# A change to a kernel

A Trainium2 kernel in raw Bass. Each change is traced through the code before it is run; then its result is given, and at the end why.

## The inputs

From the reference program:

~~~python
D_MODEL = 1024
BATCH = 1
SEQ = 512
DEPTH = 1
CHUNK = 64
N_MEM = 256
EPS = 1e-6
A_HEADS = 16
A_KV_HEADS = 2
A_HEAD_DIM = 64
A_GROUP = A_HEADS // A_KV_HEADS
WINDOW = 128
WIN_CHUNKS = WINDOW // CHUNK
KEY_SPAN = WIN_CHUNKS * CHUNK
REL_BUCKETS = 32
REL_MAX_DIST = WINDOW
X_HEADS = 4
X_HEAD_DIM = 128
POOL_WINDOWS = (2, 4, 8, 16)
POOL_GROUPS = len(POOL_WINDOWS)
POOL_GROUP_DIM = 128
POOL_WIDTH = POOL_GROUPS * POOL_GROUP_DIM
N_BRANCH = 3
D_FF = -(-8 * D_MODEL // 768) * 256
A_Q = A_HEADS * A_HEAD_DIM
A_KV = A_KV_HEADS * A_HEAD_DIM
X_Q = X_HEADS * X_HEAD_DIM
IN_COLS = A_Q + 2 * A_KV + X_Q + POOL_WIDTH + N_BRANCH * D_MODEL
kernel_name = "hybrid_swa_sink_pool_memxattn_block"
_drawn_inputs = setup_inputs
def setup_inputs(seed: int = 0) -> dict:
    key = jax.random.key(seed)
    ks = jax.random.split(key, 24)
    f32 = jnp.float32
    def nrm(k, shape, fan_in):
        return jax.random.normal(k, shape, f32) * (fan_in ** -0.5)
    def gain(k, shape):
        return jnp.ones(shape, f32) + 0.02 * jax.random.normal(k, shape, f32)
    L = DEPTH
    return {
        "x": jax.random.normal(ks[0], (BATCH, SEQ, D_MODEL), f32),
        "mem": jax.random.normal(ks[1], (BATCH, N_MEM, D_MODEL), f32),
        "norm_mix_pre": gain(ks[2], (L, D_MODEL)),
        "norm_mix_post": gain(ks[3], (L, D_MODEL)),
        "norm_mem": gain(ks[4], (L, D_MODEL)),
        "w_in": nrm(ks[5], (L, D_MODEL, IN_COLS), D_MODEL),
        "rel_bias": 0.1 * jax.random.normal(ks[6], (REL_BUCKETS, A_HEADS), f32),
        "attn_sinks": 0.5 * jax.random.normal(ks[7], (L, A_HEADS), f32),
        "w_mem_kv": nrm(ks[8], (L, D_MODEL, 2 * X_Q), D_MODEL),
        "w_pool_map": nrm(ks[9], (L, POOL_GROUPS, POOL_GROUP_DIM, POOL_GROUP_DIM), POOL_GROUP_DIM),
        "pool_scale": gain(ks[10], (L, POOL_WIDTH)),
        "w_branch_a": nrm(ks[11], (L, A_Q, D_MODEL), A_Q),
        "w_branch_x": nrm(ks[12], (L, X_Q, D_MODEL), X_Q),
        "w_branch_p": nrm(ks[13], (L, POOL_WIDTH, D_MODEL), POOL_WIDTH),
        "w_out": nrm(ks[14], (L, D_MODEL, D_MODEL), D_MODEL),
        "norm_ffn_pre": gain(ks[15], (L, D_MODEL)),
        "norm_ffn_post": gain(ks[16], (L, D_MODEL)),
        "w_ffn_gate": nrm(ks[17], (L, D_MODEL, D_FF), D_MODEL),
        "w_ffn_up": nrm(ks[18], (L, D_MODEL, D_FF), D_MODEL),
        "w_ffn_down": nrm(ks[19], (L, D_FF, D_MODEL), D_FF),
    }
def setup_inputs(seed=0):
    import zlib
    import numpy as np
    out = dict(_drawn_inputs(seed))
    spreads = {}
    factors = {'norm_mix_pre': 3.073,
     'norm_mix_post': 3.653,
     'norm_mem': 8.0,
     'rel_bias': 14.997,
     'attn_sinks': 64.0,
     'pool_scale': 9.841,
     'norm_ffn_pre': 3.447,
     'norm_ffn_post': 51.976}
    for name, (base, spread) in spreads.items():
        noise = np.random.default_rng([zlib.crc32(name.encode()), seed]).standard_normal(out[name].shape)
        drawn = base * np.exp(spread * noise) if base else spread * noise
        out[name] = __import__('jax').numpy.asarray(drawn.astype(out[name].dtype))
    for name, factor in factors.items():
        out[name] = (out[name] * factor).astype(out[name].dtype)
    return out
~~~

## The kernel

This version passes the check below. Parts that the changes do not touch are left out, as marked.

~~~python
import math
from contextlib import ExitStack
import numpy as np
import concourse.bass as bass
from concourse import mybir
F32 = mybir.dt.float32
F32R = mybir.dt.float32r
BF16 = mybir.dt.bfloat16
ALU = mybir.AluOpType
ACT = mybir.ActivationFunctionType
AX_X = mybir.AxisListType.X
P = 128
SEQ, D, N_MEM = 512, 1024, 256
TT, MT, KT = SEQ // P, N_MEM // P, D // P
CHUNK = 64
NC_ = SEQ // CHUNK
A_HEADS, HD, GROUPS = 16, 64, 2
KEYS = 2 * CHUNK
X_HEADS = 4
# ... lines 20 to 24 left out
A_SCALE = float(HD) ** -0.5
X_SCALE = float(P) ** -0.5
REL_BUCKETS = 32
K_COL = A_HEADS * HD
V_COL = K_COL + P
# ... lines 30 to 37 stand in the diff
DOWN_ORDER = (0, 3, 2, 1)
PAIRS = FT // 2 - 1
OPS = 7
# ... lines 41 to 78 left out
    for c, at in ((1, n - 2), (0, n - 6)):
# ... lines 80 to 84 left out
def encoder_block(nc, x, mem_t, g_mix_pre, g_mix_post, g_mem, w_in, rel_bias, sinks, w_mem_kv, w_pool_map,
# ... lines 86 to 89 left out
    tiles = [t for s in steps for t in s]
    tile_no = {t: n for n, t in enumerate(tiles)}
    step_end = np.cumsum([len(s) for s in steps]).tolist()
    at_stream = {g: n for n, g in enumerate(stream)}
    UNIT0 = steps.index([("q", 5)])
    copied_kinds = ("mem", "k", "v", "q", "qx", "pin", "gate")
    copied_no, merged_no = {}, {}
# ... lines 97 to 104 left out
    def sb(name, kb, shape, dt=F32):
        return nc.alloc_sbuf_tensor_at(name, shape, dt, offset=BASE + int(kb * KB))
    raw = [sb(f"raw{i}", 8 * i, [P, 2, 1024]) for i in range(2)]
    narrow_at = [16, 24, 32, 196]
    w_hi = [sb(f"w_hi{i}", a, [P, 8, P], F32R) for i, a in enumerate(narrow_at)]
    w_lo = [sb(f"w_lo{i}", a + 4, [P, 8, P], F32R) for i, a in enumerate(narrow_at)]
    hT_hi, hT_lo = sb("hT_hi", 40, [P, KT, SEQ], F32R), sb("hT_lo", 56, [P, KT, SEQ], F32R)
    memT_hi, memT_lo = sb("memT_hi", 72, [P, KT, N_MEM], F32R), sb("memT_lo", 80, [P, KT, N_MEM], F32R)
    gates = sb("gates", 72, [P, 12, SEQ])
    k_dup = sb("k_dup", 96, [P, GROUPS, CHUNK + SEQ])
    v_c = sb("v_c", 100.5, [P, NC_, P])
# ... lines 116 to 123 stand in the diff
    oa_hi, oa_lo = sb("oa_hi", 128, [P, 8, SEQ], F32R), sb("oa_lo", 144, [P, 8, SEQ], F32R)
    x_in = sb("x_in", 128, [P, TT, D])
    memT_in = sb("memT_in", 144, [P, KT, N_MEM])
    square0 = sb("square0", 152, [P, D])
    mem_sq = sb("mem_sq", 160, [P, KT, N_MEM])
    diag = sb("diag", 168, [P, MT, P])
    q = sb("q", 160, [P, 4, NC_, 2, CHUNK])
    ox_hi, ox_lo = sb("ox_hi", 160, [P, 4, SEQ], F32R), sb("ox_lo", 168, [P, 4, SEQ], F32R)
    op_hi, op_lo = sb("op_hi", 176, [P, 4, SEQ], F32R), sb("op_lo", 184, [P, 4, SEQ], F32R)
# ... lines 133 to 136 left out
    qx = sb("qx", 192, [P, X_HEADS, SEQ])
    mk = sb("mk", 200, [P, X_HEADS, N_MEM])
# ... lines 139 to 147 left out
        h2[b] = [sb(f"{b}_{part}", 148 + 8 * i + 4 * m, [P, 4, 2 * P], F32R) for m, part in enumerate(("hi", "lo"))]
    for i, b in enumerate(("T1", "T2", "T3", "T4")):
        h2[b] = [sb(f"{b}_{part}", 40 + 8 * i + 4 * m, [P, 4, 2 * P], F32R) for m, part in enumerate(("hi", "lo"))]
# ... lines 151 to 155 left out
    sums = [sb("sum_odd", 180, [P, 4, 2 * P]), sb("sum_even", 184, [P, 4, 2 * P])]
    op_at = [72, 76, 80, 16, 20, 24, 28]
    op_slot = [[sb(f"op{i}_{part}", a, [P, 4, 2 * P], F32R) for a, part in zip(at, ("hi", "lo"))]
               for i, at in enumerate(((72, 76), (80, 192), (16, 20), (24, 28)))]
# ... lines 160 to 172 left out
    ident = sb("ident", 206, [P, P])
    ones = sb("ones", 196, [P, P])
    small_at = [206.5]
    def small(name, shape):
        t = sb(name, small_at[0], shape)
        small_at[0] += 32 * math.ceil(4 * int(np.prod(shape[1:])) / 32) / KB
        return t
    sink = small("sink", [P, GROUPS, 4])
    scale_p = small("scale_p", [P, 4])
    inv_count = small("inv_count", [P, PAD])
    minus_half, warm = small("minus_half", [P, 1]), small("warm", [P, 1])
    inv_d, g_mem_c = small("inv_d", [P, 1]), small("g_mem_c", [P, KT])
    g_pre_c = small("g_pre_c", [P, KT])
# ... lines 186 to 197 stand in the diff
    norm_parts = [1] * NORM_MIX + [2, 1] * TT + [2] * TT
    norm_part = [sum(norm_parts[:n]) for n in range(len(norm_parts))]
    with ExitStack() as ctx:
        pair = [ctx.enter_context(nc.psum_tensor(f"pair{i}", [P, 2, SEQ], F32)) for i in range(4)]
        def bk(i):
# ... lines 203 to 209 stand in the diff
        early_in = sem("early_in")
        mem_loaded = [sem(f"mem_loaded{i}") for i in range(2)]
# ... lines 212 to 225 left out
        tile_full, tile_copied, tile_merged = sem("tile_full"), sem("tile_copied"), sem("tile_merged")
        scores_full, scores_read, neg_max_ready, exps_done = (sem(n) for n in ("scores_full", "scores_read", "neg_max_ready", "exps_done"))
        probs_ready, probs_turned, probsT_ready = (sem(n) for n in ("probs_ready", "probs_turned", "probsT_ready"))
        o_full, o_hi_done, o_split = sem("o_full"), sem("o_hi_done"), sem("o_split")
# ... lines 230 to 280 left out
        def wait_split_free(eng, s):
            kind, n = stream[s]
            if kind == "step" and n >= 3:
                eng.wait_ge(tile_full, step_end[n - 3])
            elif kind == "out" and n < 4:
                eng.wait_ge(tile_full, tile_no[("gate", 23)] + 1)
            elif kind == "out":
                eng.wait_ge(tile_full, len(tiles))
                eng.wait_ge(mrg_split, KT)
            elif kind == "ffn" and n < 3:
                eng.wait_ge(tile_full, len(tiles))
# ... lines 292 to 304 left out
        def split_hi(eng, s):
# ... lines 306 to 310 left out
            eng.activation(split_at(s)[0], raw_view(s), ACT.Copy).then_inc(weights_hi, 1)
        def split_lo(eng, s):
            eng.wait_ge(weights_hi, s + 1)
            hi, lo = split_at(s)
            eng.tensor_tensor(lo, raw_view(s), hi.bitcast(F32), ALU.subtract).then_inc(weights_split, 1)
        def stream_upto(step):
# ... lines 317 to 332 stand in the diff
            return v.rearrange("p (j q) -> p j q", j=4)
        E_X = KT
# ... lines 335 to 356 left out
        def _(sp):
            chunks = len(stream) // 2
            def load_half(c, h, signal):
                src, dst = chunk_halves(stream[2 * c])[h], raw_of(c)[:, h, :]
                if len(src.shape) == 3:
                    dst = dst.rearrange("p (k n) -> p k n", k=4)
                sp.dma_start(dst, src).then_inc(signal, 16)
# ... lines 364 to 384 left out
            sp.dma_start(scale_p[:, :], pool_scale).then_inc(smalls_loaded, 16)
# ... lines 386 to 390 left out
            for i in range(4 * GROUPS):
# ... lines 392 to 395 left out
                g, pr = divmod(i, 4)
# ... lines 397 to 447 left out
        def _(pool):
# ... lines 449 to 458 left out
            pool.memset(vT[:, 0:CHUNK], 0.0).then_inc(pads_ready, 1)
            pool.wait_ge(consts_ready, PAD + 2)
            chain = [1]
            def link(ins):
                chain[0] += 1
                ins.then_inc(pool_chain, 1)
                pool.wait_ge(pool_chain, chain[0])
# ... lines 466 to 476 left out
            pool.wait_ge(tile_merged, merged_no[("mem_sum", 0)])
# ... lines 478 to 484 left out
            for g, w in enumerate(POOL_WINDOWS):
                src = pooled[g % 2]
                pool.wait_ge(tile_copied, copied_no[("pin", g)])
                if g >= 1:
                    pool.wait_ge(tile_full, tile_no[("map", g - 1)] + 1)
# ... lines 490 to 497 left out
                pool.tensor_tensor(diff[:, PAD:], diff[:, PAD:], src[:, PAD:], ALU.subtract).then_inc(pool_diff_ready, 1)
# ... lines 499 to 502 left out
            for t in (1, 2):
                pool.wait_ge(turned_split, E_V + 2 * t + 2)
                for h in range(2):
                    b = f"B{h + 1}{t // 2 + 1}"
                    pool.tensor_tensor(plain[b][:, :, P * (t % 2):P * (t % 2) + P], h2_at(t, h, True).bitcast(F32),
                                       h2_at(t, h, False).bitcast(F32), ALU.add).then_inc(plain_ready, 1)
# ... lines 509 to 513 left out
        def _(act):
# ... lines 515 to 518 left out
            def mean_square(src, n, scratch, h=0):
                c = norm_part[n] + h
                act.activation(scratch, src, ACT.Square, scale=1.0 / math.sqrt(D),
                               accum_out=part_meansq[:, c:c + 1]).then_inc(squares_summed, 1)
                act.wait_ge(squares_summed, c + 1)
            def turn_hi(e):
                act.wait_ge(rows_turned, e + 1)
# ... lines 526 to 550 stand in the diff
                act.activation(o_at(u, True), o_psum(u), ACT.Copy).then_inc(o_hi_done, 1)
# ... lines 552 to 558 stand in the diff
                    act.activation(dst, src[:, 0:N_MEM], ACT.Copy).then_inc(tile_copied, 1)
                elif kind == "k":
                    act.wait_ge(pads_ready, 2)
                    for g in range(GROUPS):
                        for half in range(2):
                            ins = act.activation(k_dup[64 * half:64 * half + 64, g, CHUNK:],
                                                 src[64 * g:64 * g + 64, :], ACT.Copy)
                    ins.then_inc(tile_copied, 1)
                elif kind == "v":
                    act.activation(vT[:, CHUNK:], src, ACT.Copy).then_inc(tile_copied, 1)
                elif kind == "q":
                    act.activation(q[:, i // 2, :, i % 2, :], src.rearrange("p (c t) -> p c t", c=NC_), ACT.Copy)\
                        .then_inc(tile_copied, 1)
                elif kind == "qx":
                    act.activation(qx[:, i, :], src, ACT.Copy).then_inc(tile_copied, 1)
                elif kind == "pin":
# ... lines 575 to 577 left out
                    act.activation(pooled[i % 2][:, PAD:], src, ACT.Copy).then_inc(tile_copied, 1)
                elif kind == "gate":
                    if i >= 12:
                        act.wait_ge(mrg_split, 2 * (i // 6) - 2)
                    act.activation(gates[:, i % 12, :], src, ACT.Copy).then_inc(tile_copied, 1)
                elif kind == "map":
                    act.activation(op_hi[:, i, :], src, ACT.Copy, scale=scale_p[:, i:i + 1]).then_inc(map_hi_done, 1)
            def sigmoids(j):
                for b in range(3):
                    i = 6 * (j // 2) + 2 * b + j % 2
                    act.wait_ge(tile_copied, copied_no[("gate", i)])
                    v = gates[:, i % 12, :]
                    act.activation(v, v, ACT.Sigmoid).then_inc(sigmoid_ready, 1)
            def merged_hi(j):
                act.wait_ge(mixed_ready, j + 1)
                act.activation(mrg_hi[:, j, :], mixed[j % 2][:, :], ACT.Copy).then_inc(mrg_hi_done, 1)
# ... lines 594 to 598 left out
            for h, (loaded, n, done_hi) in enumerate(((half_in, 16, half_hi), (raw_in[0], 16, weights_hi))):
                act.wait_ge(mem_loaded[h], 16)
                for k in range(4 * h, 4 * h + 4):
                    act.activation(memT_hi[:, k, :], memT_in[:, k, :], ACT.Copy, scale=g_mem_c[:, k:k + 1])\
                       .then_inc(mem_hi_done, 1)
                act.wait_ge(loaded, n)
                ks = slice(4 * h, 4 * h + 4)
                for i in range(2):
# ... lines 607 to 615 stand in the diff
                    turned_x(1)
# ... lines 617 to 624 stand in the diff
                            take(t)
                for t in X_SQUARES.get(s, ()):
                    act.wait_ge(x_loaded[t], 16)
                    mean_square(x_in[:, t, :], NORM_X + t, square0[:, :])
                if s - 1 == X_TURNS[0]:
                    turned_x(0)
                if s == MEM_SUM - 2:
# ... lines 632 to 639 stand in the diff
                merged_hi(j)
            def h2_hi(t):
                for h in range(2):
                    act.wait_ge(rows_turned, E_V + 2 * t + h + 1)
                    act.activation(h2_at(t, h, True), as4(row_bank(t, h)), ACT.Copy)\
# ... lines 645 to 660 left out
            def operand_hi(j, m):
# ... lines 662 to 666 left out
                act.activation(op_slot[m % 4][0][:, :, :], op_source(m), ACT.Copy).then_inc(ops_hi, 1)
            def t_hi(b, n):
                act.wait_ge(plain_ready, n)
                act.activation(h2[b][0][:, :, :], plain[b][:, :, :], ACT.Copy).then_inc(t_hi_done, 1)
            def plain_copy(t):
                act.wait_ge(out_full, TT)
                for h in range(2):
                    act.wait_ge(turned_split, E_V + 2 * t + h + 1)
                    act.activation(plain[f"B{h + 1}{t // 2 + 1}"][:, :, P * (t % 2):P * (t % 2) + P], as4(row_bank(t, h)),
                                   ACT.Copy).then_inc(plain_ready, 1)
            def keep(u):
                act.activation(kept[u][:, :, :], both("A"), ACT.Copy).then_inc(kept_ready, 1)
# ... lines 679 to 681 left out
            def down_f_hi(k):
# ... lines 683 to 687 left out
                act.activation(df_hi[k % NF][:, :], f[:, k, :], ACT.Copy).then_inc(f_hi_done, 1)
# ... lines 689 to 701 left out
            act.activation(gate_out[:, 0, :], bk(2), ACT.Silu).then_inc(silu_ready, 1)
            act.wait_ge(ffn_full, 4)
            act.activation(gate_out[:, 1, :], bk(3), ACT.Silu).then_inc(silu_ready, 1)
# ... lines 705 to 747 left out
        def _(dve):
            chain = [0]
            def link(ins):
                chain[0] += 1
                ins.then_inc(vec_chain, 1)
                dve.wait_ge(vec_chain, chain[0])
            def norm_rows(dst, src, n, gain):
                dve.wait_ge(rstd_ready, n + 1)
                dve.scalar_tensor_tensor(out=dst, in0=src, scalar=rstd[:, n:n + 1], in1=gain, op0=ALU.mult,
                                         op1=ALU.mult).then_inc(rows_normed, 1)
            def turn_lo(e):
                dve.wait_ge(turned_hi, e + 1)
                dve.scalar_tensor_tensor(out=turned_at(e, False), in0=bk(4 + e % 4), scalar=g_pre_c[:, e:e + 1],
                                         in1=turned_at(e, True).bitcast(F32), op0=ALU.mult, op1=ALU.subtract)\
                   .then_inc(turned_split, 1)
            def turned_x(b):
# ... lines 764 to 772 stand in the diff
                        dve.wait_ge(bias_loaded, 16 * 16)
                        v = bias_back[:, :, :, :]
# ... lines 775 to 810 stand in the diff
                dve.tensor_tensor(o_at(u, False), o_psum(u), o_at(u, True).bitcast(F32), ALU.subtract)\
# ... lines 812 to 818 stand in the diff
                kind, j = t
                n = tile_no[t]
                b = "axp".index(kind)
                gate = gates[:, (6 * (j // 2) + 2 * b + j % 2) % 12, :]
                dve.wait_ge(tile_full, n + 1)
                dve.wait_ge(sigmoid_ready, 3 * j + 3)
# ... lines 825 to 831 stand in the diff
                    if kind == "p":
                        link(ins)
                    else:
                        ins.then_inc(mixed_ready, 1)
            def merged_lo(j):
                dve.wait_ge(mrg_hi_done, j + 1)
                dve.tensor_tensor(mrg_lo[:, j, :], mixed[j % 2][:, :], mrg_hi[:, j, :].bitcast(F32), ALU.subtract)\
                   .then_inc(mrg_split, 1)
                dve.wait_ge(mrg_split, j + 1)
# ... lines 841 to 847 stand in the diff
                    dve.tensor_scalar(meansq[:, c:c + MT], src[:, 0:MT], 1.0, EPS, ALU.mult, ALU.add).then_inc(tile_merged, 1)
                else:
                    dve.wait_ge(tile_copied, copied_no[("mem", X_HEADS - 1)])
                    scale = ap(src, 0, [list(src.ap[0]), [0, X_HEADS], [1, N_MEM]])
                    dve.tensor_tensor(mk[:, :, :], mk[:, :, :], scale, ALU.mult).then_inc(tile_merged, 1)
            def mem_sum_of_squares():
                for h in range(2):
                    dve.wait_ge(mem_squared, h + 1)
                for n in (4, 2, 1):
                    ins = dve.tensor_tensor(mem_sq[:, 0:n, :], mem_sq[:, 0:n, :], mem_sq[:, n:2 * n, :], ALU.add)
# ... lines 858 to 867 left out
            for h, (hi_done, signal) in enumerate(((half_hi, half_split), (weights_hi, weights_split))):
# ... lines 869 to 873 left out
                ks = slice(4 * h, 4 * h + 4)
                for i in range(2):
                    dve.wait_ge(hi_done, i + 1)
                    hi, lo = split_at(i)
                    dve.tensor_tensor(lo[:, ks, :], raw_view(i)[:, ks, :], hi[:, ks, :].bitcast(F32), ALU.subtract)\
# ... lines 879 to 891 stand in the diff
                    split_lo(dve, done)
                    done += 1
                for t in X_NORMS.get(s, ()):
                    dve.wait_ge(rstd_ready, NORM_X + t + 1)
                    dve.tensor_scalar(x_in[:, t, :], x_in[:, t, :], rstd[:, NORM_X + t:NORM_X + t + 1], None, ALU.mult)\
# ... lines 897 to 919 left out
                if s == 11:
                    for e in range(E_X, E_V):
                        dve.wait_ge(rows_turned, e + 1)
                        if e < E_MV:
                            c = NORM_MEM + e - E_X
                            ins = dve.tensor_scalar(mv[:, e - E_X, :, :], as4(bk(4 + e % 4)), rstd[:, c:c + 1], None,
                                                    ALU.mult)
# ... lines 927 to 934 stand in the diff
                merged_lo(j)
            def gained(t, h, n, number, y=y):
                dve.wait_ge(squares_summed, norm_part[n] + h + 1)
                dve.tensor_tensor(y[t % 2][:, 512 * h:512 * h + 512], row_bank(t, h),
                                  g_post_b[:, 512 * h:512 * h + 512], ALU.mult).then_inc(rows_gained, 1)
# ... lines 940 to 943 left out
            def h2_lo(t):
                for h in range(2):
                    dve.wait_ge(turned_hi, E_X + 2 * t + h + 1)
                    dve.tensor_tensor(h2_at(t, h, False), as4(row_bank(t, h)), h2_at(t, h, True).bitcast(F32),
                                      ALU.subtract).then_inc(turned_split, 1)
# ... lines 949 to 967 left out
            def operand_lo(j, m):
                hi, lo = op_slot[m % 4]
                dve.wait_ge(ops_hi, op_number(j, m))
                dve.tensor_tensor(lo[:, :, :], op_source(m), hi[:, :, :].bitcast(F32), ALU.subtract).then_inc(ops_split, 1)
# ... lines 972 to 988 left out
            def t_lo(b, number):
                hi, lo = h2[b]
                dve.wait_ge(t_hi_done, number)
                dve.tensor_tensor(lo[:, :, :], plain[b][:, :, :], hi[:, :, :].bitcast(F32), ALU.subtract).then_inc(t_split, 1)
            def first_f(i):
                dve.wait_ge(silu_ready, i + 1)
                dve.tensor_tensor(f[:, i, :], gate_out[:, i, :], bk(i), ALU.mult).then_inc(f_ready, 1)
# ... lines 996 to 998 left out
            def f_out(j):
                dve.wait_ge(silu_done, j)
                dve.tensor_tensor(f_pair(j), up_out[:, :, :], gate_out[:, :, :], ALU.mult).then_inc(f_ready, 2)
# ... lines 1002 to 1078 left out
        def _(pe):
# ... lines 1080 to 1091 left out
            def turn_x(e):
# ... lines 1093 to 1095 left out
                for t in range(TT):
                    ins = pe.transpose(bk(4 + e % 4)[:, P * t:P * t + P], x_in[:, t, P * e:P * e + P], ident[:, :])
                ins.then_inc(rows_turned, 1)
# ... lines 1099 to 1107 stand in the diff
                        pe.wait_ge(tile_merged, merged_no[before])
                if kind == "map":
                    pe.wait_ge(pool_diff_ready, i + 1)
                    pe.matmul(dst, w_map[:, i, :], diff_at(i)[:, PAD:], start=True, stop=True).then_inc(tile_full, 1)
# ... lines 1112 to 1125 left out
                pe.wait_ge(weights_split, at_stream[("step", s)] + 1)
                if kind == "mem":
                    xhi, xlo, dst = memT_hi, memT_lo, dst[:, 0:N_MEM]
# ... lines 1129 to 1132 left out
                if kind == "a":
                    pe.wait_ge(o_split, A_UNITS)
                if kind == "p":
                    pe.wait_ge(tile_merged, merged_no[("map", 3)])
                if kind == "x":
                    pe.wait_ge(o_split, UNITS)
                ks = {"p": range(4), "x": range(4, 8)}.get(kind, range(8))
                for k in ks:
                    kx = k - 4 if kind == "x" else k
                    if kind == "k":
# ... lines 1143 to 1149 stand in the diff
                for h, signal in enumerate((half_split, weights_split)):
                    for i in range(2):
                        pe.wait_ge(signal, i + 1)
                        for k in range(4 * h, 4 * h + 4):
                            if i == 0:
                                pe.wait_ge(mem_split, k + 1)
                            ins = three(bk(i)[:, 0:N_MEM], w_hi[i][:, k, :], w_lo[i][:, k, :], memT_hi[:, k, :],
                                        memT_lo[:, k, :], k == 0, k == KT - 1)
                        if h == 1:
                            ins.then_inc(tile_full, 1)
# ... lines 1160 to 1202 stand in the diff
                for _ in range(n):
                    pe.transpose(bk(bank)[:, 0:P], ident[:, :], ident[:, :])
            pe.wait_ge(consts_ready, PAD + 2)
            warm_up(WARM_UP, 7)
# ... lines 1207 to 1221 stand in the diff
                        turn_x(e)
                if s == 10:
                    pe.wait_ge(tile_copied, copied_no[("v", 0)])
# ... lines 1225 to 1241 left out
            for t in range(TT):
                if t == 1:
                    pe.wait_ge(tile_merged, merged_no[tiles[-1]])
# ... lines 1245 to 1332 left out
def kernel(**inputs):
# ... lines 1334 to 1337 left out
    for name in _INS:
# ... lines 1339 to 1347 left out
        elif name in ("norm_mem", "norm_mix_pre"):
# ... lines 1349 to 1353 left out
        args.append(nc.dram_tensor(f"in_{name}", a.shape, mybir.dt.from_np(a.dtype), kind="ExternalInput").ap())
# ... lines 1355 to 1358 left out
~~~

## The check

Each version is built for the chip and then run in the instruction-level simulator with its race detector on. The run must end, and the outputs must be finite and agree with the reference within bounds. A version can fail by a data race, a semaphore race, a deadlock, NaN or inf, wrong values, a read of memory that it has not written, or a refusal by the build. The simulator fills memory that was never written with NaN and refuses most reads of bytes that still belong to an earlier tile. The race detector takes semaphore waits and drains, with what follows from them, as order. Queue order serves between TensorE's matmuls and transposes, except in the row-tile case below; on another engine it does not order a compute instruction's write after an earlier compute instruction's read, whatever the distance. It also counts as data races, when nothing orders them, two engines on one PSUM bank and 32-partition quadrant, reads included; two matmuls from different row tiles of one tiling mode into one bank and quadrant; and two Pool instructions in which different Q7 cores both read or both write the same 16 partitions, the cores being counted from each operand's start partition. A wait on an engine's compute instruction covers its earlier compute instructions. Most reads of SBUF or PSUM bytes last written under another tensor's name are refused, padding included.

## Change 1, to the kernel above

~~~diff
--- before.py
+++ after.py
@@ -30,8 +30,8 @@
 QX_COL = V_COL + P
 PIN_COL = QX_COL + X_HEADS * P
 GATE_COL = PIN_COL + 4 * P
-A_UNITS = GROUPS * NC_
-X_UNITS = X_HEADS * 2
+A_UNITS = GROUPS * NC_ // 2
+X_UNITS = X_HEADS
 UNITS = A_UNITS + X_UNITS
 KB = 1024
 PAIR_OF = (2, 0, 1, 3)
@@ -116,8 +116,7 @@
     raw_early = sb("raw_early", 104.5, [P, 2, 1024])
     bias = sb("bias", 104.5, [P, GROUPS, 4, KEYS])
     mv = sb("mv", 108.5, [P, MT, X_HEADS, P])
-    probs = [sb(f"probs{i}", 112.5 + 2 * i, [P, 4, P]) for i in range(2)]
-    probsT = sb("probsT", 116.5, [P, 4, P])
+    probs = sb("probs", 112.5, [P, 8, P])
     pooled = [sb(f"pooled{i}", 118.5 + 2.0625 * i, [P, PAD + SEQ]) for i in range(4)]
     vT = sb("vT", 118.5, [P, CHUNK + SEQ])
     mrg_hi, mrg_lo = sb("mrg_hi", 96, [P, KT, SEQ], F32R), sb("mrg_lo", 112, [P, KT, SEQ], F32R)
@@ -186,12 +185,12 @@
     part_meansq = small("part_meansq", [P, 26])
     meansq = small("meansq", [P, 20])
     rstd = small("rstd", [P, 20])
-    row_max = [small(f"row_max{i}", [P, 4]) for i in range(2)]
-    neg_max = [small(f"neg_max{i}", [P, 4]) for i in range(2)]
-    sink_gap = [small(f"sink_gap{i}", [P, 4]) for i in range(2)]
-    row_sum = [small(f"row_sum{i}", [P, 4]) for i in range(2)]
-    denom = [small(f"denom{i}", [P, 4]) for i in range(2)]
-    inv_denom = [small(f"inv_denom{i}", [P, 4]) for i in range(2)]
+    row_max = small("row_max", [P, 8])
+    neg_max = small("neg_max", [P, 8])
+    sink_gap = small("sink_gap", [P, 8])
+    row_sum = small("row_sum", [P, 8])
+    denom = small("denom", [P, 8])
+    inv_denom = small("inv_denom", [P, 8])
     assert small_at[0] <= 207.8
     rel_dram = nc.dram_tensor("rel_scratch", [A_HEADS, 192], F32, kind="Internal").ap()
     NORM_X, NORM_MIX, NORM_POST, NORM_MEM = 0, TT, 3 * TT, 4 * TT
@@ -203,7 +202,18 @@
             return pair[i // 2][:, i % 2, :]
         def row_bank(t, h):
             return bk(2 * PAIR_OF[t] + h)
-        scores = pair[2]
+        scores, turned = pair[2], pair[3]
+        O_BANK = 3
+        bank_of, bank_before = [], {}
+        for n, t in enumerate(tiles):
+            step = next(i for i, end in enumerate(step_end) if n < end)
+            free = 3 if UNIT0 - 2 <= step <= UNIT0 + 2 * UNITS + 1 else 4
+            last = {b: m for m, b in enumerate(bank_of)}
+            b = min(range(free), key=lambda i: last.get(i, -1))
+            bank_of.append(b)
+            bank_before[n] = last.get(b)
+        last_in_o_bank = max(n for n, b in enumerate(bank_of) if b == O_BANK and n < step_end[UNIT0])
+        first_in_o_bank = min(n for n, b in enumerate(bank_of) if b == O_BANK and n >= step_end[UNIT0])
         def sem(name):
             return ctx.enter_context(nc.semaphore(name))
         raw_in = [sem(f"raw_in{i}") for i in range(2)]
@@ -317,16 +327,21 @@
             return at_stream[("step", min(step + 2, NS - 1))] + 1
         def unit_of(u):
             if u < A_UNITS:
-                return "a", u // NC_, u % NC_
-            return "x", (u - A_UNITS) // 2, (u - A_UNITS) % 2
+                return "a", u // (NC_ // 2), u % (NC_ // 2)
+            return "x", u - A_UNITS, 0
+        def unit_at(step, phase):
+            u, r = divmod(step - UNIT0, 2)
+            return u if r == phase and 0 <= u < UNITS else None
         def o_at(u, hi):
             kind, a, b = unit_of(u)
             if kind == "a":
-                return (oa_hi if hi else oa_lo)[:, 4 * a:4 * a + 4, CHUNK * b:CHUNK * b + CHUNK]
-            return (ox_hi if hi else ox_lo)[:, a, 2 * P * b:2 * P * b + 2 * P]
+                at = 2 * CHUNK * b
+                v = (oa_hi if hi else oa_lo)[:, 4 * a:4 * a + 4, at:at + 2 * CHUNK]
+                return v.rearrange("p j (c t) -> p c j t", c=2)
+            return (ox_hi if hi else ox_lo)[:, a, :]
         def o_psum(u):
-            v = bk(7)[:, 0:2 * P]
-            return v.rearrange("p (j q) -> p j q", j=4) if u < A_UNITS else v
+            v = bk(O_BANK)
+            return v.rearrange("p (c j t) -> p c j t", c=2, j=4) if u < A_UNITS else v
         def turned_at(e, hi):
             return (hT_hi if hi else hT_lo)[:, e, :]
         def as4(v):
@@ -526,25 +541,22 @@
                 act.activation(turned_at(e, True), bk(4 + e % 4), ACT.Copy, scale=g_pre_c[:, e:e + 1]).then_inc(turned_hi, 1)
             def probsT_copy(u):
                 act.wait_ge(probs_turned, u + 1)
-                if u >= 1:
-                    act.wait_ge(o_full, u)
-                act.activation(probsT[:, :, :], as4(bk(6)), ACT.Copy).then_inc(probsT_ready, 1)
+                act.activation(probs[:, :, :], turned[:, :, :].rearrange("p a (b k) -> p (a b) k", b=4), ACT.Copy)\
+                   .then_inc(probsT_ready, 1)
             def exps(u):
                 kind, a, b = unit_of(u)
                 act.wait_ge(neg_max_ready, u + 1)
-                pr = probs[u % 2]
                 if kind == "a":
+                    for i in range(8):
+                        act.activation(probs[:, i, :], probs[:, i, :], ACT.Exp, bias=neg_max[:, i:i + 1],
+                                       accum_out=row_sum[:, i:i + 1])
+                    act.activation(sink_gap[:, :], sink_gap[:, :], ACT.Exp).then_inc(exps_done, 1)
+                else:
+                    flat = probs[:, :, :].rearrange("p (t m) k -> p t (m k)", t=4)
                     for i in range(4):
-                        act.activation(pr[:, i, :], pr[:, i, :], ACT.Exp, bias=neg_max[u % 2][:, i:i + 1],
-                                       accum_out=row_sum[u % 2][:, i:i + 1])
-                    act.activation(sink_gap[u % 2][:, :], sink_gap[u % 2][:, :], ACT.Exp).then_inc(exps_done, 1)
-                else:
-                    act.wait_ge(probs_turned, u - 1)
-                    flat = pr[:, :, :].rearrange("p (t m) k -> p t (m k)", t=2)
-                    for i in range(2):
-                        ins = act.activation(flat[:, i, :], scores[:, i, 0:N_MEM], ACT.Exp,
-                                             bias=neg_max[u % 2][:, i:i + 1], scale=X_SCALE,
-                                             accum_out=row_sum[u % 2][:, i:i + 1])
+                        at = N_MEM * (i % 2)
+                        ins = act.activation(flat[:, i, :], scores[:, i // 2, at:at + N_MEM], ACT.Exp,
+                                             bias=neg_max[:, i:i + 1], scale=X_SCALE, accum_out=row_sum[:, i:i + 1])
                     ins.then_inc(exps_done, 1)
             def o_hi(u):
                 act.wait_ge(o_full, u + 1)
@@ -552,7 +564,7 @@
             def take(t):
                 kind, i = t
                 n = tile_no[t]
-                src = bk(n % 4)
+                src = bk(bank_of[n])
                 act.wait_ge(tile_full, n + 1)
                 if kind == "mem":
                     dst = mk[:, i, :] if i < X_HEADS else mvT[:, i - X_HEADS, :]
@@ -607,9 +619,8 @@
                     act.activation(split_at(i)[0][:, ks, :], raw_view(i)[:, ks, :], ACT.Copy).then_inc(done_hi, 1)
             done = 2
             for s in range(NS):
-                u = s - UNIT0
-                if 0 <= u - 2 < UNITS:
-                    o_hi(u - 2)
+                if unit_at(s - 2, 0) is not None:
+                    o_hi(unit_at(s - 2, 0))
                 if s >= 2 and steps[s - 2][0][0] == "p":
                     merged_hi(steps[s - 2][0][1])
                 if s - 1 == X_TURNS[-1]:
@@ -617,8 +628,6 @@
                 while done < stream_upto(s):
                     split_hi(act, done)
                     done += 1
-                if 0 <= u - 1 < UNITS:
-                    probsT_copy(u - 1)
                 if s >= 1:
                     for t in steps[s - 1]:
                         if t in copied_no or t[0] == "map":
@@ -632,8 +641,10 @@
                     for h in range(2):
                         act.activation(mem_sq[:, 4 * h:4 * h + 4, :], memT_in[:, 4 * h:4 * h + 4, :], ACT.Square)\
                            .then_inc(mem_squared, 1)
-                if 0 <= u < UNITS:
-                    exps(u)
+                if unit_at(s, 1) is not None:
+                    probsT_copy(unit_at(s, 1))
+                if unit_at(s, 0) is not None:
+                    exps(unit_at(s, 0))
                 if steps[s][0][0] == "a":
                     sigmoids(steps[s][0][1])
             for j in (KT - 2, KT - 1):
@@ -764,9 +775,12 @@
                 dve.wait_ge(gain_loaded["pre"], 16)
                 for e in range(4 * b, 4 * b + 4):
                     turn_lo(e)
+            def heads(v):
+                return v[:, :].rearrange("p (c a) -> p c a", c=2)
+            def over_chunks(v, offset, n):
+                return bass.AP(v.tensor, v.offset + offset, [list(v.ap[0]), [0, 2], [1, n]])
             def maxima(u):
                 kind, a, b = unit_of(u)
-                pr, mx = probs[u % 2], row_max[u % 2]
                 dve.wait_ge(scores_full, u + 1)
                 if kind == "a":
                     if u == 0:
@@ -775,36 +789,35 @@
                         back = bass.AP(v.tensor, v.offset + KEYS - 1, [list(v.ap[0]), [KEYS, 4 * GROUPS], [-1, KEYS]])
                         link(dve.tensor_copy(bias[:, :, :, :].rearrange("p g a k -> p (g a) k"), back))
                         dve.wait_ge(smalls_loaded, 16 * 4)
-                    if u >= 2:
-                        dve.wait_ge(probs_turned, u - 1)
-                    dve.scalar_tensor_tensor(out=pr[:, :, :].rearrange("p (a b) k -> p a b k", a=2),
-                                             in0=scores[:, :, 0:2 * KEYS].rearrange("p a (b k) -> p a b k", b=2),
-                                             scalar=A_SCALE,
-                                             in1=bias[:, a, :, :].rearrange("p (a b) k -> p a b k", a=2),
-                                             op0=ALU.mult, op1=ALU.add).then_inc(scores_read, 1)
-                    dve.wait_ge(scores_read, u + 1)
+                    for c in range(2):
+                        dve.scalar_tensor_tensor(out=probs[:, 4 * c:4 * c + 4, :].rearrange("p (a b) k -> p a (b k)", a=2),
+                                                 in0=scores[:, :, 2 * KEYS * c:2 * KEYS * c + 2 * KEYS], scalar=A_SCALE,
+                                                 in1=bias[:, a, :, :].rearrange("p (a b) k -> p a (b k)", a=2),
+                                                 op0=ALU.mult, op1=ALU.add).then_inc(scores_read, 1)
+                    dve.wait_ge(scores_read, 2 * u + 2)
                     if b == 0:
-                        link(dve.memset(pr[:, :, 0:CHUNK], -1e30))
-                    link(dve.tensor_reduce(mx[:, :], pr[:, :, :], AX_X, ALU.max))
-                    link(dve.tensor_tensor(mx[:, :], mx[:, :], sink[:, a, :], ALU.max))
-                    dve.tensor_tensor(sink_gap[u % 2][:, :], sink[:, a, :], mx[:, :], ALU.subtract)
-                    dve.tensor_scalar(neg_max[u % 2][:, :], mx[:, :], -1.0, None, ALU.mult).then_inc(neg_max_ready, 1)
-                else:
-                    link(dve.tensor_reduce(mx[:, 0:2], scores[:, :, 0:N_MEM], AX_X, ALU.max))
-                    dve.tensor_scalar(neg_max[u % 2][:, 0:2], mx[:, 0:2], -X_SCALE, None, ALU.mult)\
+                        link(dve.memset(probs[:, 0:4, 0:CHUNK], -1e30))
+                    sinks_of = over_chunks(sink[:, :, :], 4 * a, 4)
+                    link(dve.tensor_reduce(row_max[:, :], probs[:, :, :], AX_X, ALU.max))
+                    link(dve.tensor_tensor(heads(row_max), heads(row_max), sinks_of, ALU.max))
+                    dve.tensor_tensor(heads(sink_gap), sinks_of, heads(row_max), ALU.subtract)
+                    dve.tensor_scalar(neg_max[:, :], row_max[:, :], -1.0, None, ALU.mult).then_inc(neg_max_ready, 1)
+                else:
+                    link(dve.tensor_reduce(row_max[:, 0:4].rearrange("p (a b) -> p a b", a=2),
+                                           scores[:, :, :].rearrange("p a (b k) -> p a b k", b=2), AX_X, ALU.max))
+                    dve.tensor_scalar(neg_max[:, 0:4], row_max[:, 0:4], -X_SCALE, None, ALU.mult)\
                        .then_inc(neg_max_ready, 1)
             def normalise(u):
                 kind, a, b = unit_of(u)
-                pr, r = probs[u % 2], inv_denom[u % 2]
                 dve.wait_ge(exps_done, u + 1)
                 if kind == "a":
-                    link(dve.tensor_tensor(denom[u % 2][:, :], row_sum[u % 2][:, :], sink_gap[u % 2][:, :], ALU.add))
-                    link(dve.reciprocal(r[:, :], denom[u % 2][:, :]))
-                    v, n, w = pr[:, :, :], 4, KEYS
-                else:
-                    link(dve.reciprocal(r[:, 0:2], row_sum[u % 2][:, 0:2]))
-                    v, n, w = pr[:, :, :].rearrange("p (t m) k -> p t (m k)", t=2), 2, N_MEM
-                dve.tensor_tensor(v, v, r[:, 0:n].unsqueeze(2).to_broadcast([P, n, w]), ALU.mult)\
+                    link(dve.tensor_tensor(denom[:, :], row_sum[:, :], sink_gap[:, :], ALU.add))
+                    link(dve.reciprocal(inv_denom[:, :], denom[:, :]))
+                    v, n, w = probs[:, :, :], 8, KEYS
+                else:
+                    link(dve.reciprocal(inv_denom[:, 0:4], row_sum[:, 0:4]))
+                    v, n, w = probs[:, :, :].rearrange("p (t m) k -> p t (m k)", t=4), 4, N_MEM
+                dve.tensor_tensor(v, v, inv_denom[:, 0:n].unsqueeze(2).to_broadcast([P, n, w]), ALU.mult)\
                    .then_inc(probs_ready, 1)
             def o_lo(u):
                 dve.wait_ge(o_hi_done, u + 1)
@@ -812,7 +825,7 @@
                    .then_inc(o_split, 1)
             def map_lo(g):
                 dve.wait_ge(map_hi_done, g + 1)
-                dve.scalar_tensor_tensor(out=op_lo[:, g, :], in0=bk(tile_no[("map", g)] % 4), scalar=scale_p[:, g:g + 1],
+                dve.scalar_tensor_tensor(out=op_lo[:, g, :], in0=bk(bank_of[tile_no[("map", g)]]), scalar=scale_p[:, g:g + 1],
                                          in1=op_hi[:, g, :].bitcast(F32), op0=ALU.mult, op1=ALU.subtract)\
                    .then_inc(tile_merged, 1)
             def merge(t):
@@ -825,7 +838,7 @@
                 if kind == "p" and j >= 1:
                     dve.wait_ge(mixed_ready, j)
                 dst = mixed[j % 2] if kind == "a" else part
-                dve.tensor_tensor(dst[:, :], bk(n % 4), gate, ALU.mult).then_inc(tile_merged, 1)
+                dve.tensor_tensor(dst[:, :], bk(bank_of[n]), gate, ALU.mult).then_inc(tile_merged, 1)
                 dve.wait_ge(tile_merged, merged_no[t])
                 if kind != "a":
                     ins = dve.tensor_tensor(mixed[j % 2][:, :], mixed[j % 2][:, :], part[:, :], ALU.add)
@@ -841,7 +854,7 @@
             def mem_evicted(t):
                 kind, i = t
                 n = tile_no[t]
-                src = bk(n % 4)
+                src = bk(bank_of[n])
                 dve.wait_ge(tile_full, n + 1)
                 if kind == "mem_sum":
                     c = NORM_MEM
@@ -879,13 +892,14 @@
                        .then_inc(signal, 1)
             done = 2
             for s in range(NS):
-                u = s - UNIT0
-                if 0 <= u - 2 < UNITS:
-                    o_lo(u - 2)
+                if unit_at(s - 2, 0) is not None:
+                    o_lo(unit_at(s - 2, 0))
                 if s >= 2 and steps[s - 2][0][0] == "p":
                     merged_lo(steps[s - 2][0][1])
-                if 0 <= u < UNITS:
-                    maxima(u)
+                if unit_at(s, 0) is not None:
+                    maxima(unit_at(s, 0))
+                if unit_at(s, 1) is not None:
+                    normalise(unit_at(s, 1))
                 if s - 1 == X_TURNS[-1]:
                     turned_x(1)
                 while done < stream_upto(s):
@@ -927,8 +941,6 @@
                         else:
                             ins = dve.tensor_copy(v_c[:, 4 * (e - E_MV):4 * (e - E_MV) + 4, :], as4(bk(4 + e % 4)))
                         ins.then_inc(turned_split, 1)
-                if 0 <= u < UNITS:
-                    normalise(u)
             for t in steps[NS - 1]:
                 merge(t)
             for j in (KT - 2, KT - 1):
@@ -1099,9 +1111,11 @@
             def tile(t, s, midway=None):
                 kind, i = t
                 n = tile_no[t]
-                dst = bk(n % 4)
-                if n >= 4:
-                    before = tiles[n - 4]
+                dst = bk(bank_of[n])
+                if n == first_in_o_bank:
+                    pe.wait_ge(o_split, UNITS)
+                elif bank_before[n] is not None:
+                    before = tiles[bank_before[n]]
                     if before in copied_no:
                         pe.wait_ge(tile_copied, copied_no[before])
                     else:
@@ -1143,7 +1157,7 @@
                         pe.wait_ge(turned_split, k + 1)
                     ins = three(dst, whi[:, k, :], wlo[:, k, :], xhi[:, kx, :], xlo[:, kx, :],
                                 k == ks[0], k == ks[-1])
-                    if midway and k == ks[len(ks) // 2 - 1]:
+                    if midway and k == ks[5 * len(ks) // 8 - 1]:
                         midway()
                 ins.then_inc(tile_full, 1)
             def first_tiles():
@@ -1160,43 +1174,53 @@
             def unit_scores(u):
                 kind, a, b = unit_of(u)
                 if u >= 1:
-                    pe.wait_ge(scores_read if u <= A_UNITS else exps_done, u)
+                    pe.wait_ge(scores_read, 2 * min(u, A_UNITS))
                 else:
                     pe.wait_ge(turned_split, E_V)
+                if u > A_UNITS:
+                    pe.wait_ge(exps_done, u)
                 if kind == "a":
                     pe.wait_ge(tile_copied, copied_no[("q", 4 * a + 3)])
                     for pr in range(4):
                         lo = 64 * (pr // 2)
-                        ins = pe.matmul(scores[:, pr // 2, KEYS * (pr % 2):KEYS * (pr % 2) + KEYS],
-                                        q[lo:lo + 64, 2 * a + pr % 2, b, :, :].rearrange("p j t -> p (j t)"),
-                                        k_dup[lo:lo + 64, a, CHUNK * b:CHUNK * b + KEYS], start=True, stop=True)
+                        for c in range(2):
+                            at, ch = KEYS * (2 * c + pr % 2), 2 * b + c
+                            ins = pe.matmul(scores[:, pr // 2, at:at + KEYS],
+                                            q[lo:lo + 64, 2 * a + pr % 2, ch, :, :].rearrange("p j t -> p (j t)"),
+                                            k_dup[lo:lo + 64, a, CHUNK * ch:CHUNK * ch + KEYS], start=True, stop=True)
                 else:
                     pe.wait_ge(tile_copied, copied_no[("qx", a)])
                     pe.wait_ge(tile_merged, merged_no[("mem_scale", 0)])
-                    for i in range(2):
-                        at = P * (2 * b + i)
-                        ins = pe.matmul(scores[:, i, 0:N_MEM], qx[:, a, at:at + P], mk[:, a, :], start=True, stop=True)
+                    for i in range(4):
+                        at = N_MEM * (i % 2)
+                        ins = pe.matmul(scores[:, i // 2, at:at + N_MEM], qx[:, a, P * i:P * i + P], mk[:, a, :],
+                                        start=True, stop=True)
                 ins.then_inc(scores_full, 1)
             def unit_turn(u):
                 pe.wait_ge(probs_ready, u + 1)
                 if u >= 1:
                     pe.wait_ge(probsT_ready, u)
-                for i in range(4):
-                    dst = i if u < A_UNITS else 2 * (i % 2) + i // 2
-                    ins = pe.transpose(bk(6)[:, P * dst:P * dst + P], probs[u % 2][:, i, :], ident[:, :])
+                for i in range(8):
+                    at = i if u < A_UNITS else 4 * (i % 2) + i // 2
+                    ins = pe.transpose(turned[:, at // 4, P * (at % 4):P * (at % 4) + P], probs[:, i, :], ident[:, :])
                 ins.then_inc(probs_turned, 1)
             def unit_out(u):
                 kind, a, b = unit_of(u)
                 pe.wait_ge(probsT_ready, u + 1)
                 if u >= 1:
                     pe.wait_ge(o_split, u)
+                else:
+                    pe.wait_ge(tile_copied, copied_no[tiles[last_in_o_bank]])
                 if kind == "a":
-                    for half in range(2):
-                        ins = pe.matmul(bk(7)[64 * half:64 * half + 64, 0:2 * P], v_c[:, b, 64 * a:64 * a + 64],
-                                        probsT[:, 2 * half:2 * half + 2, :], start=True, stop=True)
+                    for c in range(2):
+                        for half in range(2):
+                            i = 4 * c + 2 * half
+                            ins = pe.matmul(bk(O_BANK)[64 * half:64 * half + 64, 2 * P * c:2 * P * c + 2 * P],
+                                            v_c[:, 2 * b + c, 64 * a:64 * a + 64], probs[:, i:i + 2, :],
+                                            start=True, stop=True)
                 else:
                     for m in range(MT):
-                        ins = pe.matmul(bk(7)[:, 0:2 * P], mv[:, m, a, :], probsT[:, 2 * m:2 * m + 2, :],
+                        ins = pe.matmul(bk(O_BANK), mv[:, m, a, :], probs[:, 4 * m:4 * m + 4, :],
                                         start=(m == 0), stop=(m == MT - 1))
                 ins.then_inc(o_full, 1)
             def warm_up(n, bank):
@@ -1207,15 +1231,14 @@
             pe.wait_ge(ones_ready, 2)
             first_tiles()
             for s in range(2, NS):
-                u = s - UNIT0
-                if 0 <= u < UNITS:
-                    unit_scores(u)
-                midway = (lambda: unit_turn(u - 1)) if 0 <= u - 1 < UNITS else None
+                if unit_at(s - 2, 0) is not None:
+                    unit_out(unit_at(s - 2, 0))
+                if unit_at(s, 0) is not None:
+                    unit_scores(unit_at(s, 0))
+                midway = (lambda: unit_turn(unit_at(s, 1))) if unit_at(s, 1) is not None else None
                 for t in steps[s]:
                     tile(t, s, midway)
                     midway = None
-                if 0 <= u - 1 < UNITS:
-                    unit_out(u - 1)
                 if s in X_TURNS:
                     b = X_TURNS.index(s)
                     for e in range(4 * b, 4 * b + 4):
~~~

### Trace

1. The hunks in order.
- Constants: A_UNITS 16→8, X_UNITS 8→4, UNITS 24→12.
- SBUF: one `probs` [P,8,P] at 112.5 KB replaces `probs0`, `probs1` and `probsT`.
- Smalls: six pairs of [P,4] become six single [P,8] tensors.
- PSUM: `scores` is banks 4-5, `turned` is banks 6-7, `O_BANK` is 3, and tiles use a `bank_of` table with 3 or 4 free banks.
- Helpers: `unit_of`, `unit_at`, `o_at` and `o_psum` are rewritten.
- ACT: `probsT_copy` copies in place into `probs`; `exps` does 8 or 4 rows; the loop moves `probsT_copy` after the takes.
- DVE: `maxima` and `normalise` are widened, `scores_read` rises twice per "a" unit, and `normalise` moves ahead of the splits.
- PE: new tile bank waits, the midway point at 5/8, wider scores/turn/out, and `unit_out` at the start of a step.

2. Space. `probs` takes 8·128·4 = 4096 bytes, 112.5 to 116.5 KB, below `pooled` at 118.5 and directly after `mv` (108.5 + 4). A [P,8] small takes 32 bytes, where each [P,4] was already rounded up to 32, so the smalls shrink by 192 bytes. The assert on 207.8 stays satisfied.

3. Schedule. `unit_at(step, phase)` gives unit 0 at UNIT0 (scores) and UNIT0+1 (turn), with its output at UNIT0+2. Unit 4, the first of group 1, is at UNIT0+8. Unit 8, the first "x", is at UNIT0+16. Unit 11 has scores at UNIT0+22 and its output at UNIT0+24. Formerly group 1 began at u=8, step UNIT0+8, and x at u=16, step UNIT0+16. The q, qx and mem_scale needs therefore fall on the same steps.

4. Can in-place `probs` lose data? For unit u the writers and readers run: `maxima` → `exps` → `normalise` (probs_ready) → eight transposes (probs_turned) → `probsT_copy`, which waits `probs_turned, u + 1` → `unit_out`, which waits `probsT_ready, u + 1`. The removed `o_full` wait protected the old `probsT`. The next writer is `maxima(u+1)` for "a", or `exps(u+1)` for "x". At step UNIT0+2u+2 DVE first runs `o_lo(u)`, which waits o_hi_done u+1; ACT first runs `o_hi(u)`, which waits o_full u+1. Both engines thus pass `unit_out(u)` before overwriting `probs`.

5. Single-buffered smalls, taken for u=1.
- `maxima(1)` writes `row_max`, last read by unit 0's `neg_max` instruction on DVE. Queue order would not order that, but `normalise(0)` waited exps_done 1, which ACT raised after neg_max_ready 1.
- `neg_max` and `sink_gap` were read by `exps(0)`, covered by the same wait. The later read of `sink_gap` by `denom` is linked.
- `row_sum` is rewritten by `exps(1)` after neg_max_ready 2, and that DVE increment covers the earlier `normalise(0)` reads.
- `inv_denom` was read by the last multiply of `normalise(0)`. Its rewrite follows `o_lo(0)`, which depends on probs_ready 1 through PE and ACT.

6. Scores banks. Unit u waits `scores_read, 2 * min(u, A_UNITS)`: 2 for u=1, 14 for u=7, 16 for u=8. Each "a" unit raises it twice, so those are exact totals. For u=9 to 11, exps_done u is added; that covers ACT's reads, and DVE's reduce precedes them through neg_max_ready. Could the K=64 matmuls bring two row tiles into one bank? `pr // 2` picks both the partition half and the bank, so row 0 writes only bank 4 and row 64 only bank 5.

7. Indices for "a". Scores columns are 128·(2c+pr%2) in bank pr//2. `maxima` takes columns 256c to 256c+255 of both banks into `probs[4c..4c+3]`, so index is 4c+pr. Masking touches `probs[:, 0:4, 0:CHUNK]` for b=0, that is chunk 0 only. `over_chunks` repeats the four sinks with step 0, matching `heads` (c, a). Transposes keep index i at bank i//4, and the copy restores i. Output c, half reads `probs[:, 4c+2half : +2]`, 256 columns at 256c. `o_psum` reads (c, j, t) = 2·4·64 = 512, and `o_at` orders `oa` as c, j, t with the same shape. The four matmuls are each complete groups; a later start clears bits, not data, as the Trainium skill's PSUM page says.

8. Indices for "x". Scores for block i are at bank i//2, column 256·(i%2). The reduce gives four maxima in order 2a+b = i. `flat` puts block t, half m at probs index 2t+m. The turn sends i to 4·(i%2)+i//2 = 4m+t. `unit_out` reads `probs[:, 4m:4m+4, :]`, N=512 in one bank, accumulating m=0 then m=1. This matches `ox[:, a, :]`. DVE has only one PSUM input in each of these instructions.

9. `turned`, banks 6-7. `unit_turn(0)` follows `unit_scores(0)`, which waits `turned_split, E_V`, so the earlier transposes are read out. Later turns wait probsT_ready u. ACT's copy spans two banks as contiguous fp32, strides 512 and 128, and splits legally.

10. Bank 3. Tiles from step UNIT0-2 through UNIT0+25 have only banks 0-2. `unit_out(0)` waits for the copy of the last earlier tile in bank 3. Later ones wait o_split u, and `o_lo` itself follows `o_hi`, so ACT and DVE reads are both covered. The first tile returning waits `o_split, UNITS` = 12, raised by DVE at UNIT0+24, before that tile's step. Would `copied_no[tiles[last_in_o_bank]]` meet a DVE-evicted tile and fail by key? The step list is left out; this cannot be decided.

11. Tile rotation. `bank_of` chooses the least recently used bank and starts 0,1,2,3, which agrees with `bk(i)` in `first_tiles`. `bank_before` picks copied or merged by the predecessor's kind. All printed readers (`take`, `map_lo`, `merge`, `mem_evicted`) use the table.

12. Is there a cycle? Take phase 1, step s. PE's first tile calls the turn midway, needing `normalise` from DVE iteration s, which comes ahead of its splits and needs exps from ACT iteration s-1. ACT's `probsT_copy` now follows takes of step s-1, already issued by PE before step s. Splitting for step s+2 waits for tiles of step s-1. At s+1, `unit_out` needs that copy, and the tiles there use weights split at iteration s-1. No edge points forward. With 8 k-slices the midway index is 4, with 4 slices it is 1; both exist.

13. Tail and overlays. "a" tiles wait o_split 8 and "x" tiles 12, reached no later in steps than before. `ox` overlays `q`, but `o_hi(8)` follows PE's `unit_out(8)`, after the last q read by `unit_scores(7)`. Final rows in banks 4-7 come behind the x tiles' o_split 12.

14. Weighing. No printed line shows a fault. The riskiest new access is the overwrite of single `probs`, closed by `dve.wait_ge(o_hi_done, u + 1)` and `act.wait_ge(o_full, u + 1)` ahead of the next unit. What remains uncertain is the unseen step list behind the bank 3 lookup. The forecast is a pass.

Verdict before the run: it passes the check (chance of passing: 85 in 100).

### Result

The version passed the check.

## Why change 1 passed

A near version failed with a data race:

~~~text
PsumBankConflict: PSUM bank conflict (core 0): PE WRITE(pair2) and the earlier PE WRITE(pair2) both use PSUM bank 4, partitions 0-31, and nothing orders them: the earlier instruction is PE instruction #455 and engine PE is only synchronized with PE instructions through #428. PSUM collision: two Tensor Engine matmuls from different row tiles (stationary operands at SBUF partitions 0 and 64, tiling mode 64x128) write the same PSUM bank quadrant (partitions 0-127 and 0-127) without ordering. The PE array runs different row tiles of one tiling mode concurrently; on trn2 this is NRT error 1004 (PSUM_COLLISION) at 4 or more fp32 columns per matmul and silently wrong sums at 1-2 columns.
[cut]
~~~

From that version to this one:

~~~diff
--- before.py
+++ after.py
@@ -790,9 +790,10 @@
                         link(dve.tensor_copy(bias[:, :, :, :].rearrange("p g a k -> p (g a) k"), back))
                         dve.wait_ge(smalls_loaded, 16 * 4)
-                    dve.scalar_tensor_tensor(out=probs[:, :, :].rearrange("p (c a) k -> p c (a k)", c=2),
-                                             in0=scores[:, :, :], scalar=A_SCALE,
-                                             in1=over_chunks(bias[:, :, :, :], 4 * KEYS * a, 4 * KEYS),
-                                             op0=ALU.mult, op1=ALU.add).then_inc(scores_read, 1)
-                    dve.wait_ge(scores_read, u + 1)
+                    for c in range(2):
+                        dve.scalar_tensor_tensor(out=probs[:, 4 * c:4 * c + 4, :].rearrange("p (a b) k -> p a (b k)", a=2),
+                                                 in0=scores[:, :, 2 * KEYS * c:2 * KEYS * c + 2 * KEYS], scalar=A_SCALE,
+                                                 in1=bias[:, a, :, :].rearrange("p (a b) k -> p a (b k)", a=2),
+                                                 op0=ALU.mult, op1=ALU.add).then_inc(scores_read, 1)
+                    dve.wait_ge(scores_read, 2 * u + 2)
                     if b == 0:
                         link(dve.memset(probs[:, 0:4, 0:CHUNK], -1e30))
@@ -1174,7 +1175,9 @@
                 kind, a, b = unit_of(u)
                 if u >= 1:
-                    pe.wait_ge(scores_read if u <= A_UNITS else exps_done, u)
+                    pe.wait_ge(scores_read, 2 * min(u, A_UNITS))
                 else:
                     pe.wait_ge(turned_split, E_V)
+                if u > A_UNITS:
+                    pe.wait_ge(exps_done, u)
                 if kind == "a":
                     pe.wait_ge(tile_copied, copied_no[("q", 4 * a + 3)])
@@ -1182,6 +1185,6 @@
                         lo = 64 * (pr // 2)
                         for c in range(2):
-                            ch = 2 * b + c
-                            ins = pe.matmul(scores[:, c, KEYS * pr:KEYS * pr + KEYS],
+                            at, ch = KEYS * (2 * c + pr % 2), 2 * b + c
+                            ins = pe.matmul(scores[:, pr // 2, at:at + KEYS],
                                             q[lo:lo + 64, 2 * a + pr % 2, ch, :, :].rearrange("p j t -> p (j t)"),
                                             k_dup[lo:lo + 64, a, CHUNK * ch:CHUNK * ch + KEYS], start=True, stop=True)
~~~

The most fragile place is the layout of the eight K=64 score matmuls. `lo = 64 * (pr // 2)` starts their stationary operands at partition 0 for pr 0 and 1, and at partition 64 for pr 2 and 3, so they are two different row tiles.

The deciding rule is given by the message, the check's text and the Trainium skill's PSUM page alike: matmuls from different row tiles of one tiling mode may not share a bank and quadrant unordered. The TensorE queue does not supply that order.

The near version wrote `scores[:, c, KEYS * pr:KEYS * pr + KEYS]`, so each of banks 4 and 5 took both row tiles. The message names bank 4, partitions 0 and 64, mode 64x128. Likely the pair is a c=0 matmul with pr 2 or 3 against one with pr 0 or 1; only #455 is named, and no pr is.

This version writes `scores[:, pr // 2, at:at + KEYS]`, so the bank follows the row tile: partition 0 only to bank 4, partition 64 only to bank 5. The kernel before the change was protected by the same `pr // 2`.

The reader follows the layout: two instructions over c each take 256 columns of both banks, `scores_read` rises twice, and `pe.wait_ge(scores_read, 2 * min(u, A_UNITS))` counts both.

On a chip. No chip run of this version is shown, and a pass in the simulator leaves that open.

The trace in hindsight. The forecast was right. Step 6 decided it: it asked whether the K=64 matmuls could bring two row tiles into one bank and closed that with `pr // 2` as the bank index, which the near version lacks. It also recounted the doubled `scores_read` waits as 2, 14 and 16. Step 14 ranked the overwrite of `probs` as riskiest instead; no run tests that choice.



Step 10 left open whether `copied_no[tiles[last_in_o_bank]]` meets a tile that has no copy; the step list is left out, and the build going through settles that lookup. Step 13's claim about the final rows in banks 4 to 7 rested partly on lines left out; the clean run found no conflict there.

To carry over. When K=64 matmuls are regrouped to fill more columns, check that each PSUM bank and quadrant still takes only one row tile, and that the reading instructions and their semaphore totals follow the new layout.
